# A change to a kernel

A Trainium2 kernel in raw Bass. Each change is traced through the code before it is run; then its result is given, and at the end why.

## The inputs

From the reference program:

~~~python
D_MODEL = 1024
BATCH = 1
SEQ = 256
DEPTH = 2
DEC_BATCH = 8
DEC_SEQ = 4
PAST_LEN = 2048
PAGE_SIZE = 128
D_MIX = D_MODEL
GROUP_W = D_MIX // 4
H_A = 4
HD_A = GROUP_W // H_A
CONV_W = 4
LRU_C = 8.0
H_B = 4
DK_B = GROUP_W // H_B
DV_B = GROUP_W // H_B
H_C = 4
DK_C = GROUP_W // H_C
DV_C = GROUP_W // H_C
H_D = 4
DK_D = GROUP_W // H_D
DV_D = GROUP_W // H_D
CHUNK = 64
ROPE_BASE = 10000.0
D_FF = 2816
N_EXPERTS = 8
TOP_K = 2
D_FF_EXPERT = 1408
N_DENSE = (DEPTH + 1) // 2
N_MOE = DEPTH // 2
ALPHA = (2.0 * DEPTH) ** 0.25
BETA = (8.0 * DEPTH) ** -0.25
LN_EPS = 1e-5
HEAD_EPS = 1e-6
NEG_BIG = -1e30
LB_FLOOR = 1e-30
PROJ_SIZES = (GROUP_W, GROUP_W,
              H_B * DK_B, H_B * DK_B, H_B * DV_B, H_B * DV_B, H_B, H_B,
              H_C * DK_C, H_C * DK_C, H_C * DV_C, H_C * DV_C,
              H_D * DK_D, H_D * DK_D, H_D * DV_D, H_D * DV_D)
D_IN = sum(PROJ_SIZES)
kernel_name = 'hybrid_rglru_mlstm_retnet_hgrn2_decode_step'
~~~

The reference program's inputs, by name, type and shape:

~~~text
x_prompt: float32 [1, 256, 1024]
x_sample: float32 [8, 4, 1024]
state_rglru_h: float32 [2, 8, 256]
state_rglru_conv: float32 [2, 8, 3, 256]
state_mlstm_C: float32 [2, 8, 4, 64, 64]
state_mlstm_n: float32 [2, 8, 4, 64]
state_mlstm_m: float32 [2, 8, 4]
state_ret_S: float32 [2, 8, 4, 64, 64]
state_hgrn_S: float32 [2, 8, 4, 64, 64]
w_in: float32 [2, 1024, 3592]
w_out: float32 [2, 1024, 1024]
ln_mix_g: float32 [2, 1024]
ln_mix_b: float32 [2, 1024]
ln_ffn_g: float32 [2, 1024]
ln_ffn_b: float32 [2, 1024]
conv_w: float32 [2, 4, 256]
conv_b: float32 [2, 256]
lru_wr: float32 [2, 4, 64, 64]
lru_br: float32 [2, 256]
lru_wi: float32 [2, 4, 64, 64]
lru_bi: float32 [2, 256]
lru_lambda: float32 [2, 256]
mlstm_bi: float32 [2, 4]
mlstm_bf: float32 [2, 4]
mlstm_norm_g: float32 [2, 256]
ret_norm_g: float32 [2, 256]
hgrn_lb: float32 [2, 256]
hgrn_norm_g: float32 [2, 256]
ffn_w1: float32 [1, 1024, 2816]
ffn_w3: float32 [1, 1024, 2816]
ffn_w2: float32 [1, 2816, 1024]
moe_router: float32 [1, 1024, 8]
moe_router_b: float32 [1, 8]
moe_w1: float32 [1, 8, 1024, 1408]
moe_w3: float32 [1, 8, 1024, 1408]
moe_w2: float32 [1, 8, 1408, 1024]
~~~

## The kernel

This version passes the check below. Parts that the changes do not touch are left out, as marked.

~~~python
from contextlib import ExitStack
import numpy as np
import concourse.bass as bass
from concourse import mybir
F32 = mybir.dt.float32
U32 = mybir.dt.uint32
ALU = mybir.AluOpType
ACT = mybir.ActivationFunctionType
AX_X = mybir.AxisListType.X
P = 128
D, KT = 1024, 8
SEQ, NB, DSEQ = 256, 8, 4
NS = NB * DSEQ
T = SEQ + NS
DEPTH, GW, NH, HD = 2, 256, 4, 64
PAST = 2048
D_FF, NE, D_FE = 2816, 8, 1408
# ... lines 18 to 21 left out
LN_EPS, HEAD_EPS = 1e-5, 1e-6
VAR_FLOOR = 1e-37
TINY = 2.0 ** -60
WP = 3 + SEQ + NB * (3 + DSEQ)
# ... lines 26 to 29 left out
NEG = -1e30
ORDER = (FD, QD, KB, QB, XA, VB, KC, QC, ID, VC, GA, GD, GC, OB)
N_IN = 2 * len(ORDER)
CAP, NG, GT = 96, 3, 32
HALVES = slice(0, P), slice(P, T)
HALF_OUT, HALF_DOWN = 6, 5
# ... lines 36 to 41 stand in the diff
W3_AT = (2, 3, 4, 5, 6, 7, 8, 15)
STORES = 3 * 2 + 2
HR = P // NH
VEC = {}
# ... lines 46 to 56 left out
early_tables_in tables_in columns_in x_in_0 x_in_1 gate_weights_in levels_zeroed lru_in s0_in prep prep_exp
in_ps in_ev out_ps out_x up_ps up_silu ffn_h down_ps down_x x_ready mixed vm_ready states_stored
gate_ps gate_dv gate_ac lru_ps lru_dv lru_ac hg_ps hg_dv hg_ac ret_ps ret_dv ret_ac ml_ps ml_dv ml_ac
th_ac
# ... lines 61 to 67 stand in the diff
    "gate_ps": "gates gif mcol mb",
    "gate_dv": "gsb lif abs rows mcol",
    "gate_ac": "exp ln rows mb",
    "lru_ps": "gates",
# ... lines 72 to 87 left out
def shape_tables():
    parts, where, at = [], {}, 0
    def put(name, a):
        nonlocal at
        a = np.asarray(a, np.float32)
        full = np.zeros((P,) + a.shape[1:], np.float32)
        full[:a.shape[0]] = a
        flat = full.reshape(P, -1)
        where[name] = (at, a.shape[0], a.shape[1:])
        parts.append(flat)
        at += flat.shape[1]
    r = np.arange(P)
# ... lines 100 to 108 stand in the diff
    pos = np.concatenate([np.arange(SEQ), PAST + np.tile(np.arange(DSEQ), NB)]).astype(np.float32)
    inv = (np.float32(10000.0) ** (-np.arange(half, dtype=np.float32) / np.float32(half))).astype(np.float32)
    ang = (pos[None, :] * inv[:, None]).astype(np.float32)
    rows = r % HD % half
    put("cos", np.cos(ang.astype(np.float64))[rows])
    put("sin", np.sin(ang.astype(np.float64))[rows] * np.where(r % HD < half, -1.0, 1.0)[:, None])
    j = r[:, None]
    i_seq = np.arange(SEQ)[None]
    s_i = np.arange(NS)[None]
    sample_ok = (j < NS) & (j // DSEQ == s_i // DSEQ) & (j <= s_i)
    dist = np.concatenate([i_seq - j, np.arange(P)[None] - j, np.where(sample_ok, s_i - j, -1)], 1)
    put("causal", np.where(dist >= 0, 0.0, NEG))
    lg = np.log1p(-(2.0 ** (-5.0 - np.arange(NH))))
# ... lines 122 to 126 left out
    w[:, 2] = np.exp(lg[None] * (DSEQ - 1 - j % DSEQ))
    put("retkeyw", w * HD ** -0.5)
    head_of = np.stack([r // HD, 2 + r // HD], 1)
    put("retinter", np.exp(lg[head_of][:, :, None] * (1 + np.arange(NS) % DSEQ)))
    put("retstate", np.exp(lg[head_of] * DSEQ))
    put("batchmask", (np.arange(NS)[:, None] // DSEQ == np.arange(NB)[None]))
# ... lines 133 to 136 left out
    lv.append(j == r[None])
    put("levels", np.stack(lv, 1))
    t = np.arange(T)
    start4 = (t >= SEQ) & ((t - SEQ) % DSEQ == 0)
# ... lines 141 to 147 stand in the diff
        def sb(name, shape):
            return ctx.enter_context(nc.sbuf_tensor(name, shape, F32))
        S = {n: ctx.enter_context(nc.semaphore(n)) for n in SEMAPHORES}
        def mark(name, step, l):
# ... lines 152 to 156 left out
            issued[name] += 1
            assert issued[name] == mark(name, step, l)[1], (name, step, l)
            ins.then_inc(S[name], 1)
        loaded = {}
        full = [ctx.enter_context(nc.semaphore(f"slot_full_{i}")) for i in range(11)]
        w1_full = [ctx.enter_context(nc.semaphore(f"w1_full_{k}")) for k in range(4)]
        w3_full = [ctx.enter_context(nc.semaphore(f"w3_full_{k}")) for k in range(4)]
        w2_full = [ctx.enter_context(nc.semaphore(f"w2_full_{j}")) for j in range(NCH)]
        UP = sb("up_slots", [P, 11, 2048])
        OV = sb("overlay", [P, 11264])
        TB = sb("tables", [P, tab.shape[1]])
        X = sb("x", [P, KT, T])[:, :, :]
        CO_ = sb("columns", [P, NCOL])
        OUTC = sb("out_cols", [P, 96])
        MB = sb("mix_or_moe", [P, 8576])
# ... lines 172 to 174 left out
        SM = sb("small", [P, 600])
        LC = sb("layer_consts", [P, 16])
        PS = ctx.enter_context(nc.psum_tensor("ps", [P, 8, 512], F32))
        def tb(name):
            at, rows, shape = where[name]
            n = int(np.prod(shape))
            a = TB[0:rows, at:at + n]
            if len(shape) == 2:
                a = a.rearrange("p (a b) -> p a b", a=shape[0])
            return a
        def cut(buf, at, *shape):
            a = buf[:, at:at + int(np.prod(shape))]
            if len(shape) == 2:
                a = a.rearrange("p (a b) -> p a b", a=shape[0])
            if len(shape) == 3:
                a = a.rearrange("p (a b c) -> p a b c", a=shape[0], b=shape[1])
            if len(shape) == 4:
                a = a.rearrange("p (a b c d) -> p a b c d", a=shape[0], b=shape[1], c=shape[2])
            return a
# ... lines 194 to 201 left out
        ROWS = OV[:, (NPT + KT) * T:11264]
# ... lines 203 to 210 left out
        lg_hg = cut(scr, 9530, 2, T)
        VT = cut(MB, 0, 3, 6 * P)
        KTK = cut(MB, 2304, 2, 3, 2 * P)
        S0 = cut(MB, 3840, 3, 2 * NB * HD)
        WT = cut(MB, 6912, NH, WS)
        UPF = UP[:, :, :].rearrange("p a b -> p (a b)")
        W1 = [UPF[:, D_FE * i:D_FE * (i + 1)] for i in W1_AT]
        W3 = [UPF[:, D_FE * i:D_FE * (i + 1)] for i in W3_AT]
        UPW = UPF[:, 0:16 * D_FE].rearrange("p (s n) -> p s n", n=D_FE)
        W1_PAIR = [UPW[:, W1_AT[k]:W1_AT[k] + 2] for k in range(0, KT, 2)]
        W3_PAIR = [UPW[:, W3_AT[k]:W3_AT[k] + 2] for k in range(0, KT - 2, 2)] + [UPW[:, 8:16:7]]
        W2ALL = cut(OV, 0, FT, D)
        W2 = [W2ALL[:, i] for i in range(FT)]
        W2_PARTS = ((0, 3), (3, 6), (6, 9), (9, FT))
# ... lines 225 to 237 stand in the diff
        GROW = TB[0:NE, free_tb + 3 * D + 2 * T:free_tb + 3 * D + 3 * T]
        vec = {name: VE[:, at:at + n] for name, (at, n) in VEC.items()}
        def slot(s):
            return UP[:, s, :].rearrange("p (k n) -> p k n", k=8)
        def panels(name):
            return [[A[name][l, i] for i in range(A[name].shape[1])] for l in range(A[name].shape[0])]
# ... lines 244 to 249 left out
        rli, rlf, rtmp = ROWS[:, 0:T], ROWS[:, T:2 * T], ROWS[:, 2 * T:3 * T]
# ... lines 251 to 267 left out
        GELU = cut(scr, 7866, 2, T)
        SD_ML, RR_ML = ROWS[:, 0:T], ROWS[:, T:2 * T]
        SD_HG, RR_HG = ROWS[:, 2 * T:3 * T], SM[:, 0:T]
        SD_RET, RR_RET = ROWS[:, 0:T], SM[:, T:2 * T]
        NL = len(LEVELS) + 1
        LG, SEL, PB, GTOK = (SM[:, 24 * i:24 * i + 24].rearrange("p (t e) -> p t e", t=3) for i in range(4))
        TOP = SM[:, 96:120].rearrange("p (t e) -> p t e", t=3)
        EQ = SM[:, 120:168].rearrange("p (n t e) -> p n t e", n=2, t=3)
# ... lines 276 to 284 stand in the diff
        block = ctx.enter_context(nc.Block())
        def level_view(x, s):
            w = SEQ if s >= DSEQ else T
# ... lines 288 to 296 left out
        def _(sp):
            def x_half_in(i):
                k = slice(4 * i, 4 * i + 4)
                sp.dma_start(X[:, k], A["x"].rearrange("p (k t) -> p k t", k=KT)[:, k]).then_inc(S[f"x_in_{i}"], 16)
            def refill(s, key, src, nk=KT):
                loaded[key] = loaded.get(("n", s), 0) + 16
                loaded["n", s] = loaded[key]
                sp.dma_start(UP[:, s, 0:nk * 256], src).then_inc(full[s], 16)
            for l in range(DEPTH):
                if l:
                    sp.wait_ge(*mark("gate_ps", "gates", l - 1))
                sp.dma_start(WG[:, :, :], A["w_gates"][l].rearrange("p (k n) -> p k n", k=KT)).then_inc(S["gate_weights_in"], 16)
                if l == 0:
                    x_half_in(0)
                if l:
                    sp.wait_ge(S["up_ps"], 11)
                for i, tile in enumerate(ORDER):
                    if i >= 2:
                        sp.wait_ge(S["in_ps"], N_IN * l + 2 * i - 2)
                    refill(i % 2, ("in", l, i), w_in[l][i])
                    if l == 0 and i == 0:
                        x_half_in(1)
                        sp.dma_start(TB[:, 0:P], tab[:, 0:P]).then_inc(S["early_tables_in"], 16)
                        sp.dma_start(TB[:, late_tb:], tab[:, late_tb:]).then_inc(S["early_tables_in"], 16)
                    if l == 0 and i == 1:
                        sp.dma_start(TB[:, P:late_tb], tab[:, P:late_tb]).then_inc(S["tables_in"], 16)
                    if i == 6:
                        if l:
                            sp.wait_ge(S["down_ps"], 3)
                        for u in range(3):
                            refill(2 + u, ("out", l, u), w_out[l][u])
                    if i == 12:
                        sp.wait_ge(*mark("ml_ps", "states", l))
                        refill(5, ("out", l, 3), w_out[l][3])
                if l == 0:
                    for n in range(11):
                        if n == 1:
                            sp.wait_ge(*mark("mixed", "B", 0))
                        elif n > 1:
                            sp.wait_ge(S["up_ps"], n - 1)
                        for j, (s, w) in enumerate(zip(UP_SLOTS[n % 2], (f_w1, f_w3))):
                            if n == 0:
                                sp.wait_ge(S["in_ps"], N_IN - 2 + 2 * j)
                            refill(s, ("up", n, j), w[0][n])
                    sp.wait_ge(S["out_ps"], HALF_OUT)
                    for m in range(4):
                        if m > 1:
                            sp.wait_ge(S["down_ps"], m - 1)
                        for j, s in enumerate(DOWN_SLOTS[m % 2]):
                            nk = min(8, 22 - 8 * j)
                            refill(s, ("down", m, j), f_w2[0][m][:, 2048 * j:2048 * j + 256 * nk], nk)
            w1, w3, w2 = (A[n][0] for n in ("moe_w1", "moe_w3", "moe_w2"))
            def up_weights(pairs, sems, w, e, step):
                rows = w[e].rearrange("(p k) n -> p k n", k=KT)
                for i in range(KT // 2):
# ... lines 352 to 357 stand in the diff
                    if e:
                        sp.wait_ge(S["dn_step"], FT * (e - 1) + end)
                    sp.dma_start(W2ALL[:, i:end, :], rows[:, i:end, :]).then_inc(w2_full[j], 16)
            sp.wait_ge(S["in_ps"], 2 * N_IN)
            rows = w1[0].rearrange("(p k) n -> p k n", k=KT)
            for i in range(KT // 2):
                if i == 1:
                    sp.wait_ge(*mark("mixed", "B", 1))
                sp.dma_start(W1_PAIR[i], rows[:, 2 * i:2 * i + 2, :]).then_inc(w1_full[i], 16)
            sp.wait_ge(S["out_ps"], 2 * HALF_OUT)
            up_weights(W3_PAIR, w3_full, w3, 0, S["u3_step"])
            for e in range(1, NE):
                up_weights(W1_PAIR, w1_full, w1, e, S["u1_step"])
                up_weights(W3_PAIR, w3_full, w3, e, S["u3_step"])
# ... lines 372 to 388 stand in the diff
            pool.memset(scr[:, 5562:7866], 0.0).then_inc(S["levels_zeroed"], 1)
            for l in range(DEPTH):
                if l:
                    pool.wait_ge(S["lru_ps"], l)
                    for e in range(NE):
                        pool.dma_start(XG[CAP * e:CAP * e + CAP, :], tab[0:CAP, 0:D]).then_inc(S["xg_zeroed"], 16)
                pool.dma_start(LW[:, :, :, :], A["lru_w"][l].rearrange("p (r a n) -> p r a n", r=2, a=2)).then_inc(S["lru_in"], 16)
                if l:
                    pool.wait_ge(S["states_stored"], 16 * STORES * l)
                for kind in range(3):
                    pool.dma_start(S0[:, kind], A["states"][l, kind]).then_inc(S["s0_in"], 16)
# ... lines 400 to 429 left out
            pool.wait_ge(S["idx_ready"], 1)
            for t in range(3):
                r = P if t < 2 else NS
                for n in range(2):
                    pool.indirect_dma_start(XG, bass.IndirectOffsetOnAxis(ap=SLOT[0:r, n, t:t + 1], axis=0),
                                            XTK[0:r, t, :], None).then_inc(S["x_sent"], 16)
            pool.wait_ge(S["x_sent"], 96)
            def expert_tokens(e):
                src = XG[CAP * e:CAP * e + CAP, :].rearrange("(g t) (q n) -> q t g n", g=NG, q=NCH)
                for q in range(NCH):
                    pool.dma_start(XGT[e % 2][GT * q:GT * q + GT], src[q]).then_inc(S[f"xgt_in_{e % 2}"], 16)
            expert_tokens(0)
            expert_tokens(1)
            for e in range(NE - 2):
                pool.wait_ge(S["xe_done"], e + 1)
# ... lines 445 to 457 stand in the diff
        @block.tensor
        def _(pe):
            def mm(o, lhsT, rhs, start=True, stop=True):
                return pe.matmul(o, lhsT, rhs, start=start, stop=stop)
            def tr(o, src, k):
                return pe.transpose(o, src, ident[0:k, 0:k])
            def mean(q, h, evicted, count):
# ... lines 465 to 468 left out
                mm(PS[:, 6, c], tb("lnmean"), XS[:, c], True, False)
                pe.wait_ge(evicted, count)
                mm(PS[:, 6, c], tb("lnmean"), X[:, 6, c], False, False)
                mm(PS[:, 6, c], tb("lnmean"), X[:, 7, c], False, True).then_inc(S["ln_mean_ps"], 1)
# ... lines 473 to 935 left out
            for t in range(3):
                n = P if t < 2 else NS
                for i in range(t + 1):
                    r = P if i < 2 else NS
                    w = (tb("before") if i == t else onesc)[0:r, 0:n]
# ... lines 941 to 945 left out
            def up_step(e, k, w, sem, step, first_bank):
                if k % 2 == 0:
                    pe.wait_ge(sem[k // 2], 16 * (e + 1))
                for g in range(NG):
                    for j in range(NCH):
# ... lines 951 to 966 stand in the diff
                pe.wait_ge(S["gate_row"], 1)
                for t in range(3):
                    n = P if t < 2 else NS
                    last = tr(PS[0:NE, 0, t * P:t * P + n], GTOK[0:n, t], n)
                last.then_inc(S["d_gate_ps"], 1)
                for e in range(NE):
                    pe.wait_ge(S[f"xgt_in_{e % 2}"], 64 * (e // 2 + 1))
                    pe.sem_inc(S["xe_done"], 1)
                pe.wait_ge(S["xtk_done"], 6)
                for t in range(3):
                    n = P if t < 2 else NS
                    for k in range(KT):
                        last = tr(PS[:, 1 + 2 * t + k // 4, (k % 4) * P:(k % 4) * P + n], XTK[0:n, t, k::KT], n)
                last.then_inc(S["d_x_ps"], 1)
                pe.wait_ge(S["d_x"], 1)
                for e in range(NE):
                    if e:
                        pe.wait_ge(S["moe_h"], FT * e)
                    mm(PS[:, 0, 0:T], ident[0:NE, e:e + 1].to_broadcast([NE, P]), GROW).then_inc(S["d_gate_ps"], 1)
# ... lines 986 to 988 left out
                    for i in range(FT):
                        if i >= 2:
                            pe.wait_ge(S["moe_h"], FT * e + i - 1)
                        for half, w in enumerate((W1, W3)):
                            for k in range(KT):
                                last = mm(PS[:, 1 + 2 * (i % 2) + half, 0:T], w[k][:, i::FT], X[:, k],
                                          k == 0, k == KT - 1)
                        last.then_inc(S["d_up"], 1)
                    pe.wait_ge(S["d_up"], FT * e + FT)
                    pe.sem_inc(S["u1_step"], KT)
# ... lines 999 to 1010 stand in the diff
                pe.wait_ge(S["d_ye"], 1 + KT * NE)
                for t in range(3):
                    n = P if t < 2 else NS
                    for k in range(KT):
                        last = tr(PS[0:n, 2 * t + k // 4, (k % 4) * P:(k % 4) * P + P], YE[:, k, t * P:t * P + n], P)
                last.then_inc(S["d_dn"], 1)
            with pe.Else():
                pe.wait_ge(S["xtk_done"], 6)
                pe.wait_ge(S["idx_ready"], 1)
                for e in range(NE):
                    a, b = (0, 3) if e % 2 == 0 else (3, 0)
                    pe.wait_ge(S["xe_done"], e + 1)
                    if e:
                        pe.wait_ge(S["moe_h"], NG * e)
                    for k in range(KT):
                        up_step(e, k, W1, w1_full, S["u1_step"], a)
                    for k in range(KT):
                        if k == 0 and e >= 2:
                            pe.wait_ge(S["y_ev"], NG * (e - 1))
                        up_step(e, k, W3, w3_full, S["u3_step"], b)
# ... lines 1031 to 1037 stand in the diff
                return act.activation(o, i, fn, **kw)
            act.wait_ge(S["prep"], 1)
            f(N0S[:, 0:4], N0S[:, 0:4], ACT.Exp).then_inc(S["prep_exp"], 1)
            act.wait_ge(S["prep"], 2)
            f(N0S[:, 40:44], N0S[:, 40:44], ACT.Exp).then_inc(S["prep_exp"], 1)
            def sqrt_ready():
                f(N0S[:, 63:64], onesc[:, 0:1], ACT.Sqrt)
            def squares(q, h):
                for i in range(2):
                    act.wait_ge(S["ln_xc"], 4 * q + 2 * h + i + 1)
                    f(SQS[q][:, 4 * i:4 * i + 4, HALVES[h]], X[:, 4 * i:4 * i + 4, HALVES[h]], ACT.Square
                      ).then_inc(S["ln_sq"], 1)
            def shifts(q, l, h, b):
                c = HALVES[h]
                act.wait_ge(S["ln_var_ps"], 2 * q + h + 1)
                f(SDEV[:, c], PS[:, 7, c], ACT.Sqrt, bias=LN_EPS).then_inc(S["ln_sd"], 1)
# ... lines 1054 to 1057 left out
            def mix(l):
# ... lines 1059 to 1062 left out
                def tile(i):
                    n = ORDER[i // 2] + i % 2
                    act.wait_ge(S["in_ps"], N_IN * l + i + 1)
                    f(proj[:, n], PS[:, i % 2, 0:T], ACT.Copy).then_inc(S["in_ev"], 1)
# ... lines 1067 to 1129 left out
                for name, g, dst in (("lru_br", 2, r_), ("lru_bi", 4, ig_)):
                    for p in range(2):
                        last = f(dst[:, p, 0:WC], PS[:, g + p, 0:WC], ACT.Tanh, scale=0.5,
                                 bias=vec[name][:, 2 * l + p:2 * l + p + 1])
# ... lines 1134 to 1218 left out
            with act.If(dense):
                for e in range(NE):
                    for i in range(FT):
                        act.wait_ge(S["d_up"], FT * e + i + 1)
                        if e or i >= 2:
# ... lines 1224 to 1230 stand in the diff
                    for g in range(NG):
                        f(HID[e % 2][:, g], PS[:, 3 * (e % 2) + g, 0:CH], ACT.Silu).then_inc(S["moe_s"], 1)
                def rows_out(e):
                    act.wait_ge(S["dn_step"], FT * (e + 1))
                    if e:
                        act.wait_ge(S["y_sent"], 64 * e)
                    for g in range(NG):
                        f(YB[:, g], PS[:, 3 * ((e + 1) % 2) + g, 0:CO], ACT.Copy).then_inc(S["y_ev"], 1)
                    act.wait_ge(S["y_ev"], NG * (e + 1))
                    dst = YG[CAP * e:CAP * e + CAP, :].rearrange("(g t) (c n) -> c t g n", g=NG, c=NCH)
                    for c in range(NCH):
                        act.dma_start(dst[c], YB[GT * c:GT * c + GT, :, :]).then_inc(S["y_sent"], 16)
                silu(0)
# ... lines 1244 to 1257 stand in the diff
            def link(ins):
                chain[0] += 1
                ins.then_inc(S["dve_chain"], 1)
                v.wait_ge(S["dve_chain"], chain[0])
            def sig(ins, s, n):
                ins.then_inc(s, 1)
                v.wait_ge(s, n)
            tt, ts, stt, cp = v.tensor_tensor, v.tensor_scalar, v.scalar_tensor_tensor, v.tensor_copy
            M, AD, SU, MX, MN = ALU.mult, ALU.add, ALU.subtract, ALU.max, ALU.min
# ... lines 1267 to 1302 left out
            def residual(m, c, bank, evicted):
                x2 = X[:, 2 * m:2 * m + 2, c]
                stt(x2, x2, ALPHA, PS[:, bank:bank + 2, c], M, AD).then_inc(evicted, 1)
# ... lines 1306 to 1316 left out
            def center(q, h):
# ... lines 1318 to 1320 left out
                for i in range(2):
                    x4 = X[:, 4 * i:4 * i + 4, c]
                    tt(x4, x4, PS[:, 6, c].unsqueeze(1).to_broadcast([P, 4, n]), SU).then_inc(S["ln_xc"], 1)
# ... lines 1324 to 1328 left out
            def scale(q, l, h, g):
# ... lines 1330 to 1336 left out
            def mix(l):
# ... lines 1338 to 1346 left out
                def gate_bias():
                    need("gate_ps", "gif")
                    ts(rli, PS[:, 4, 0:T], GB[:, 0, l:l + 1], None, AD)
                    end_wait(ts(rlf, PS[:, 5, 0:T], GB[:, 1, l:l + 1], None, AD), "gate_dv", "lif")
                    end(stt(rtmp, rlf, -1.0, rlf, M, MX), "gate_dv", "abs")
                def gate_rows():
# ... lines 1353 to 1359 stand in the diff
                    link(tt(rlf[:, SEQ:T:DSEQ], rli[:, SEQ:T:DSEQ], N0S[:, 48:56], MX))
                    link(v.tensor_tensor_scan(rm, rtmp, rlf, 0.0, AD, MX))
                    cp(M1[:, 0:1], rm[:, SEQ - 1:SEQ])
                    cp(M1[:, 1:1 + NB], rm[:, SEQ + DSEQ - 1:T:DSEQ])
                    tt(rli, rli, rb, SU)
                    link(tt(rb, rb, rm, SU))
                    m0b = M0[:, l, :].unsqueeze(2).to_broadcast([P, NB, DSEQ])
                    tt(risc.rearrange(four, b=NB), rb[:, SEQ:T].rearrange(four, b=NB), m0b, AD)
                    ts(rtmp[:, 0:SEQ], rli[:, 0:SEQ], rb[:, SEQ - 1:SEQ], None, AD)
                    aend = rb[:, SEQ + DSEQ - 1:T:DSEQ].unsqueeze(2).to_broadcast([P, NB, DSEQ])
                    end(tt(rtmp[:, SEQ:T].rearrange(four, b=NB), rli[:, SEQ:T].rearrange(four, b=NB), aend, AD),
                        "gate_dv", "rows")
                def gate_cols():
                    need("gate_ps", "mcol")
                    cp(mcol[:, 0:2], PS[:, 6, 0:16].rearrange("p (t k h) -> p t k h", t=2, k=2))
                    end_wait(cp(mcol[0:NS, 2], PS[0:NS, 6, 16:24].rearrange("p (k h) -> p k h", k=2)), "gate_dv", "mcol")
# ... lines 1376 to 1651 left out
                end_wait(cp(SC0[:, :, :], PS[:, 4, 0:P].rearrange("p (a v) -> p a v", a=2)), "hg_dv", "c0")
# ... lines 1653 to 1696 left out
            for l in range(DEPTH):
# ... lines 1698 to 1718 left out
                if l == 0:
# ... lines 1720 to 1740 left out
                    scale(1, 0, 0, "ln_ffn_g")
                    down_part(5, 3, second, 4)
                    v.wait_ge(S["down_x"], HALF_DOWN)
                    center(1, 1)
# ... lines 1745 to 1751 stand in the diff
            for t in range(3):
                last = v.max(TOP[:, t], LG[:, t])
            link(last)
# ... lines 1755 to 1757 left out
            link(cp(CHOICE, TOPI[:, :, 0:2].rearrange("p t n -> p n t")))
            iota = tb("iota8").unsqueeze(1).to_broadcast([P, 3, NE])
            for n in range(2):
                last = tt(EQ[:, n], iota, CHOICE[:, n].unsqueeze(2).to_broadcast([P, 3, NE]), ALU.is_equal)
            link(last)
            sig(tt(SEL, EQ[:, 0], EQ[:, 1], AD), S["sel_done"], 1)
# ... lines 1764 to 1771 left out
            link(v.tensor_reduce(ROW, PICK, AX_X, AD))
            tt(SLOT[:, 0], ROW[:, 0], ROW[:, 1], MN)
            tt(SLOT[:, 1], ROW[:, 0], ROW[:, 1], MX).then_inc(S["idx_ready"], 1)
            link(v.tensor_reduce(ZSUM[0:1, 0:1], PS[0:1, 1, 0:NE], AX_X, MX))
            sig(ts(FLAG[:, :], ZSUM[0:1, 0:1], float(CAP), None, ALU.is_gt), S["flag_ready"], 1)
            v.wait_ge(S["gate_exp"], 1)
            link(ts(G1, E2, 1.0, None, AD))
            link(v.reciprocal(G1, G1))
            tt(FIRST, ROW[:, 0], ROW[:, 1], ALU.is_lt)
            link(tt(G2, G1, E2, M))
            link(tt(GDIF, G1, G2, SU))
# ... lines 1783 to 1788 stand in the diff
                link(tt(GTOK, EQ[:, 0], G1.unsqueeze(2).to_broadcast([P, 3, NE]), M))
                link(tt(SEL, EQ[:, 1], G2.unsqueeze(2).to_broadcast([P, 3, NE]), M))
                tt(GTOK, GTOK, SEL, AD).then_inc(S["gate_row"], 1)
                v.wait_ge(S["d_gate_ps"], 1)
                v.wait_ge(S["x_sent"], 96)
                link(cp(GROW, PS[0:NE, 0, 0:T]))
                v.wait_ge(S["d_x_ps"], 1)
                ts(YE, X, ALPHA, None, M).then_inc(S["d_ye"], 1)
                v.wait_ge(S["d_ye"], 1)
                for t in range(3):
                    n = P if t < 2 else NS
                    for i in range(2):
                        last = cp(X[:, 4 * i:4 * i + 4, t * P:t * P + n],
                                  PS[:, 1 + 2 * t + i, :].rearrange("p (k t) -> p k t", k=4)[:, :, 0:n])
                last.then_inc(S["d_x"], 1)
                for e in range(NE):
                    v.wait_ge(S["d_gate_ps"], e + 2)
                    for i in range(FT):
                        v.wait_ge(S["moe_s"], FT * e + i + 1)
                        h = sil_d[:, i % 2]
                        link(tt(h, h, PS[:, 2 + 2 * (i % 2), 0:T], M))
                        tt(hid_d[:, i], h, PS[:, 0, 0:T], M).then_inc(S["moe_h"], 1)
# ... lines 1811 to 1815 left out
                v.wait_ge(S["glo_in"], 48)
                for t in range(3):
                    n = P if t < 2 else NS
                    v.wait_ge(S[f"ghi_in_{t}"], 16)
# ... lines 1820 to 1827 stand in the diff
                def tokens(e):
                    v.wait_ge(S[f"xgt_in_{e % 2}"], 64 * (e // 2 + 1))
                    if e >= 2:
                        v.wait_ge(S["u3_step"], KT * (e - 1))
                    for g in range(NG):
                        last = v.transpose(XE[e % 2][:, :, GT * g:GT * g + GT],
                                           XGT[e % 2][:, g].rearrange("p (n k) -> p k n", k=KT))
                    last.then_inc(S["xe_done"], 1)
                def hidden(e):
                    v.wait_ge(S["u3_step"], KT * (e + 1))
                    for g in range(NG):
                        v.wait_ge(S["moe_s"], NG * e + g + 1)
                        h = HID[e % 2][:, g]
                        tt(h, h, PS[:, 3 * ((e + 1) % 2) + g, 0:CH], M).then_inc(S["moe_h"], 1)
                def hidden_cols(e):
                    if e:
                        v.wait_ge(S["dn_step"], FT * e)
                    for g in range(NG):
                        v.wait_ge(S["moe_h"], NG * e + g + 1)
                        v.transpose(HT[:, g], HID[e % 2][:, g].rearrange("p (q i) -> p i q", i=FT)).then_inc(S["ht_done"], 1)
                tokens(0)
                v.wait_ge(S["x_sent"], 96)
                link(ts(XTK, XTK, ALPHA, None, M))
                for e in range(NE):
                    if e:
# ... lines 1853 to 1880 stand in the diff
    l, d, _ = w.shape
    out = np.empty((l, len(starts), P, d // P * width), np.float32)
    for i, c in enumerate(starts):
        out[:, i] = w[:, :, c:c + width].reshape(l, d // P, P, width).transpose(0, 2, 1, 3).reshape(l, P, -1)
    return out
def _arrays(a):
    x = np.concatenate([a["x_prompt"].reshape(SEQ, D), a["x_sample"].reshape(NS, D)], 0)
    arrays = {"x": x.T.reshape(KT, P, T).transpose(1, 0, 2).reshape(P, KT * T)}
    bias = np.zeros((P, 2, DEPTH), np.float32)
    bias[0:P:HR, 0], bias[0:P:HR, 1] = a["mlstm_bi"].T, a["mlstm_bf"].T
# ... lines 1891 to 1919 left out
def _results(r):
    c = r["columns"].transpose(0, 2, 1)
    def rows(at, shape):
# ... lines 1923 to 1935 left out
def kernel(**inputs):
# ... lines 1937 to 1943 left out
    tables, where = shape_tables()
    arrays["in_shape_tables"] = tables
    tab = nc.dram_tensor("in_shape_tables", tables.shape, F32, kind="ExternalInput").ap()
# ... lines 1947 to 1950 left out
~~~

## The check

Each version is built for the chip and then run in the instruction-level simulator with its race detector on. The run must end, and the outputs must be finite and agree with the reference within bounds. A version can fail by a data race, a semaphore race, a deadlock, NaN or inf, wrong values, a read of memory that it has not written, or a refusal by the build. The simulator fills memory that was never written with NaN and refuses most reads of bytes that still belong to an earlier tile. The race detector takes semaphore waits and drains, with what follows from them, as order. Queue order serves between TensorE's matmuls and transposes, except in the row-tile case below; on another engine it does not order a compute instruction's write after an earlier compute instruction's read, whatever the distance. It also counts as data races, when nothing orders them, two engines on one PSUM bank and 32-partition quadrant, reads included; two matmuls from different row tiles of one tiling mode into one bank and quadrant; and two Pool instructions in which different Q7 cores both read or both write the same 16 partitions, the cores being counted from each operand's start partition. A wait on an engine's compute instruction covers its earlier compute instructions. Most reads of SBUF or PSUM bytes last written under another tensor's name are refused, padding included.

## Change 1, to the kernel above

~~~diff
--- before.py
+++ after.py
@@ -36,6 +36,7 @@
 NCH = 4
 CH, CO = D_FE // NCH, D // NCH
 FT = D_FE // P
+SLOT_AT = (((6, 0), (7, 0), (6, T)), ((6, P), (7, P), (7, T)), ((6, SEQ), (7, SEQ), (6, T + P)))
 UP_SLOTS = ((0, 1), (6, 7))
 DOWN_SLOTS = ((2, 3, 4), (8, 9, 10))
 W1_AT = (0, 1, 9, 10, 11, 12, 13, 14)
@@ -61,7 +62,7 @@
 x_sum ln_mean_ps ln_sq ln_fold ln_var_ps ln_xc ln_sd ln_xn z_xc dve_chain
 y_stored logits_ps xtk_ps xtk_done flag_ready lg_ready xg_zeroed lg_read sel_done pos_ps
 idx_ready gate_exp x_sent xgt_in_0 xgt_in_1 xe_done d_x d_x_ps u1_step u3_step ht_done dn_step
-moe_s moe_h y_ev y_sent glo_in ghi_in_0 ghi_in_1 ghi_in_2 ln_rows_in z_sq z_sd y_rows gate_row d_up
+moe_s moe_h y_ev y_last y_sent gh_ready gh_ps gt_ready comb_ps base_ready sample_in z_total zs_ps glo_in ghi_in_0 ghi_in_1 ghi_in_2 ln_rows_in z_sq z_sd y_rows gate_row d_up
 d_dn d_ye d_gate_ps
 """.split()
 STEPS = {
@@ -100,9 +101,9 @@
     put("ident", np.eye(P))
     put("iota8", np.ones((P, 1)) * np.arange(NE)[None])
     put("slot0", np.ones((P, 1)) * (CAP * np.arange(NE))[None])
-    put("before", r[:, None] < r[None])
     put("ones", np.ones((P, P)))
     put("lnmean", np.full((P, P), 1.0 / D))
+    put("before", r[:, None] < r[None])
     put("headmean", (r[:, None] // HD == r[None] // HD) / HD)
     half = HD // 2
     put("swap", r[:, None] == (r[None] // HD) * HD + (r[None] % HD + half) % HD)
@@ -141,7 +142,8 @@
     put("gatesel", (r % 32)[:, None, None] == np.where(r % 32 == 0, r // 32, -NH)[None, None] + NH * np.arange(2)[None, :, None])
     put("keep128", np.ones((P, 1)) * (1.0 - (start4 | (t == 0) | (t == P)))[None])
     put("keep256", np.ones((P, 1)) * (1.0 - (start4 | (t == 0)))[None])
-    put("negstart", np.ones((P, 1)) * np.where(start4, NEG, 0.0)[None])
+    put("lastslot", np.ones((P, 1)) * (CAP * (NE - 1) + np.arange(CAP))[None])
+    put("tokmean", (r[:, None] % GT == r[None] % GT) / D)
     return np.ascontiguousarray(np.concatenate(parts, 1)), where
 def decoder_kernel(nc, A, out, tab, where):
     with ExitStack() as ctx:
@@ -225,13 +227,17 @@
         XE = [cut(MB, 768 * i, KT, CAP) for i in range(2)]
         XGT = [cut(MB, 1536 + 768 * i, NG, D // NCH) for i in range(2)]
         HID = [cut(MB, 3584 + NG * CH * i, NG, CH) for i in range(2)]
-        free_tb, late_tb = where["headmean"][0], where["gatesel"][0]
-        XTK = cut(TB, free_tb, 3, D)
-        YB = cut(TB, free_tb + 3 * D, NG, CO)
+        free_tb, late_tb = where["before"][0], where["gatesel"][0]
+        XTK = cut(TB, free_tb + NG * CO, 3, D)
+        YB = cut(TB, free_tb, NG, CO)
         HT = cut(TB, free_tb + 3 * D + NG * CO, NG, FT, GT)
-        GLO = cut(UPF, 9 * D_FE, 3, D)
-        GHI = cut(UPF, 9 * D_FE + 3 * D, 3, D)
-        LNROWS = cut(UPF, 9 * D_FE + 6 * D, 2, D)
+        GLO, GHI = cut(OV, 0, 3, D), cut(OV, 3 * D, 3, D)
+        LNROWS, LNLAST = cut(OV, 6 * D, 2, D), cut(OV, 8 * D, 2, CO)
+        ZLAST = OV[:, 8 * D + 2 * CO:8 * D + 3 * CO]
+        W2LAST = [UPF[:, 9 * D_FE + D * i:9 * D_FE + D * i + D] for i in range(8)]
+        W2LAST += [UPF[:, 0:D], UPF[:, D:2 * D], W2[FT - 1]]
+        GH = cut(MB, 2 * KT * CAP, 3, NG, NCH * GT)
+        GTR = cut(MB, 0, NG, T)
         hid_d = cut(MB, 3584, FT, T)
         sil_d = cut(TB, free_tb + 3 * D, 2, T)
         YE = cut(TB, free_tb, KT, T)
@@ -276,9 +282,9 @@
         PICK = SM[:, 168:216].rearrange("p (n t e) -> p n t e", n=2, t=3)
         CHOICE, ROW = (SM[:, at:at + 6].rearrange("p (n t) -> p n t", n=2) for at in (216, 222))
         E2, G1, G2, FIRST, GDIF, GLOW, GHIGH = (SM[:, 228 + 3 * i:231 + 3 * i] for i in range(7))
-        ZSUM, ZMEAN, ZSQ, ZSD = (SM[:, 249 + 3 * i:252 + 3 * i] for i in range(4))
+        ZSUM, ZMEAN, ZSQ, ZSD, HIGH, GEARLY = (SM[:, 249 + 3 * i:252 + 3 * i] for i in range(6))
         TOPI = ctx.enter_context(nc.sbuf_tensor("top_index", [P, 3, 8], U32))
-        SLOT = ctx.enter_context(nc.sbuf_tensor("slot_index", [P, 2, 3], U32))
+        SLOT = ctx.enter_context(nc.sbuf_tensor("slot_index", [P, 3, 3], U32))
         FLAG = ctx.enter_context(nc.sbuf_tensor("dense_flag", [1, 1], mybir.dt.int32))
         XG = nc.dram_tensor("expert_tokens", (NE * CAP, D), F32, kind="Internal").ap()
         YG = nc.dram_tensor("expert_rows", (NE * CAP, D), F32, kind="Internal").ap()
@@ -352,6 +358,18 @@
                     if e:
                         sp.wait_ge(step, KT * (e - 1) + 2 * i + 2)
                     sp.dma_start(pairs[i], rows[:, 2 * i:2 * i + 2, :]).then_inc(sems[i], 16)
+            def last_down_weights():
+                rows = w2[NE - 1].rearrange("(p i) d -> p i d", i=FT)
+                wide = UPF[:, 9 * D_FE:9 * D_FE + 8 * D].rearrange("p (i d) -> p i d", d=D)
+                pair = UPF[:, 0:2 * D].rearrange("p (i d) -> p i d", d=D)
+                sp.wait_ge(S["u1_step"], KT * NE)
+                for j in range(2):
+                    sp.dma_start(wide[:, 3 * j:3 * j + 3], rows[:, 3 * j:3 * j + 3, :]).then_inc(w2_full[j], 16)
+                sp.dma_start(wide[:, 6:8], rows[:, 6:8, :]).then_inc(w2_full[2], 16)
+                sp.dma_start(pair[:, 0:1], rows[:, 8:9, :]).then_inc(w2_full[2], 16)
+                sp.dma_start(pair[:, 1:2], rows[:, 9:10, :]).then_inc(w2_full[3], 16)
+                sp.wait_ge(S["dn_step"], FT * (NE - 1))
+                sp.dma_start(W2ALL[:, FT - 1:FT], rows[:, FT - 1:FT, :]).then_inc(w2_full[3], 16)
             def down_weights(e):
                 rows = w2[e].rearrange("(p i) d -> p i d", i=FT)
                 for j, (i, end) in enumerate(W2_PARTS):
@@ -372,17 +390,21 @@
                 if e == 1:
                     sp.wait_ge(S["x_ready"], 6 * KT)
                 down_weights(e - 1)
-            down_weights(NE - 1)
-            sp.wait_ge(S["u1_step"], KT * NE)
+            last_down_weights()
+            sp.wait_ge(S["dn_step"], FT * (NE - 1))
             for i, name in enumerate(("ln_ffn_g", "ln_ffn_b")):
                 sp.dma_start(LNROWS[:, i], A[name][1:2, :].to_broadcast([P, D])).then_inc(S["ln_rows_in"], 16)
+                for c in range(NCH):
+                    sp.dma_start(LNLAST[GT * c:GT * c + GT, i], A[name][1:2, CO * c:CO * c + CO].to_broadcast([GT, CO])
+                                 ).then_inc(S["ln_rows_in"], 16)
+            sp.wait_ge(S["base_ready"], 1)
+            for c in range(NCH):
+                sp.dma_start(ZLAST[GT * c:GT * c + GT, :], XTK[0:NS, 2, CO * c:CO * c + CO]).then_inc(S["sample_in"], 16)
             yp = out["y_prompt"].rearrange("a (t p) d -> (a t) p d", p=P)
             for t in range(2):
                 sp.wait_ge(S["y_rows"], t + 1)
                 sp.dma_start(yp[t], XTK[:, t]).then_inc(S["y_stored"], 16)
-            sp.wait_ge(S["y_rows"], 3)
-            sp.dma_start(out["y_sample"].rearrange("b t d -> (b t) d"), XTK[0:NS, 2]).then_inc(S["y_stored"], 16)
-            sp.wait_ge(S["y_stored"], 48)
+            sp.wait_ge(S["y_stored"], 16 * (2 + NCH))
         @block.gpsimd
         def _(pool):
             pool.dma_start(CO_[:, :], A["columns"]).then_inc(S["columns_in"], 16)
@@ -445,13 +467,12 @@
                 expert_tokens(e + 2)
             def rows_back(n, t, sem):
                 r = P if t < 2 else NS
-                pool.indirect_dma_start((GLO, GHI)[n][0:r, t, :], None, YG[0:CAP * (NE - 1 + n), :],
-                                        bass.IndirectOffsetOnAxis(ap=SLOT[0:r, n, t:t + 1], axis=0)).then_inc(sem, 16)
-            pool.wait_ge(S["u1_step"], KT * NE)
+                pool.indirect_dma_start((GLO, GHI)[n][0:r, t, :], None, YG[0:CAP * (NE - 1), :],
+                                        bass.IndirectOffsetOnAxis(ap=SLOT[0:r, 2 * n, t:t + 1], axis=0)).then_inc(sem, 16)
+            pool.wait_ge(S["idx_ready"], 2)
             pool.wait_ge(S["y_sent"], 64 * (NE - 1))
             for t in range(3):
                 rows_back(0, t, S["glo_in"])
-            pool.wait_ge(S["y_sent"], 64 * NE)
             for t in range(3):
                 rows_back(1, t, S[f"ghi_in_{t}"])
             pool.wait_ge(S["states_stored"], 16 * DEPTH * STORES)
@@ -951,16 +972,44 @@
                         last = mm(PS[GT * j:GT * j + GT, first_bank + g, 0:CH], XE[e % 2][:, k, GT * g:GT * g + GT],
                                   w[k][:, CH * j:CH * j + CH], k == 0, k == KT - 1)
                 last.then_inc(step, 1)
+            def w2_part(e, j):
+                return w2_full[j], 16 * (e + 1) + (16 if e == NE - 1 and j >= 2 else 0)
             def down(e, first_bank):
+                w2 = W2LAST if e == NE - 1 else W2
                 pe.wait_ge(S["ht_done"], NG * (e + 1))
                 for i in range(FT):
                     if i % 3 == 0:
-                        pe.wait_ge(w2_full[i // 3], 16 * (e + 1))
+                        pe.wait_ge(*w2_part(e, i // 3))
                     for g in range(NG):
                         for c in range(NCH):
                             last = mm(PS[GT * c:GT * c + GT, first_bank + g, 0:CO], HT[:, g, i],
-                                      W2[i][:, CO * c:CO * c + CO], i == 0, i == FT - 1)
+                                      w2[i][:, CO * c:CO * c + CO], i == 0, i == FT - 1)
                     last.then_inc(S["dn_step"], 1)
+            def last_slots():
+                pe.wait_ge(S["gh_ready"], 1)
+                for t in range(3):
+                    n = P if t < 2 else NS
+                    for g in range(NG):
+                        bank, at = SLOT_AT[t][g]
+                        last = tr(PS[:, bank, at:at + n], GH[0:n, t, g], n)
+                last.then_inc(S["gh_ps"], 1)
+            def last_rows():
+                pe.wait_ge(S["gt_ready"], 1)
+                pe.wait_ge(S["y_ev"], NG * (NE - 1))
+                pe.wait_ge(S["y_last"], NG)
+                for t, chunks in ((0, (range(NCH),)), (1, ((0, 2), (1, 3)))):
+                    for some in chunks:
+                        for g in range(NG):
+                            for c in some:
+                                r = slice(GT * c, GT * c + GT)
+                                o = PS[:, 3 + c, 0:CO] if t == 0 else PS[:, c // 2, CO * (c % 2):CO * (c % 2) + CO]
+                                last = mm(o, GTR[r, g, t * P:t * P + P], YB[r, g], g == 0, g == NG - 1)
+                    last.then_inc(S["comb_ps"], 1)
+                for g in range(NG):
+                    for c in range(NCH):
+                        r = slice(GT * c, GT * c + GT)
+                        last = mm(PS[r, 7, 0:CO], GTR[r, g, SEQ:T], YB[r, g], g == 0, g == NG - 1)
+                last.then_inc(S["comb_ps"], 1)
             pe.wait_ge(S["flag_ready"], 1)
             dense = pe.value_load(FLAG[0:1, 0:1], min_val=0, max_val=1)
             with pe.If(dense):
@@ -999,12 +1048,13 @@
                     pe.sem_inc(S["u3_step"], KT)
                     pe.wait_ge(S["moe_h"], FT * e + FT)
                     for j in range(NCH):
-                        pe.wait_ge(w2_full[j], 16 * (e + 1))
+                        pe.wait_ge(*w2_part(e, j))
+                    w2 = W2LAST if e == NE - 1 else W2
                     for m in range(KT):
                         if m >= 2 or e:
                             pe.wait_ge(S["d_ye"], 1 + KT * e + max(m - 1, 0))
                         for i in range(FT):
-                            last = mm(PS[:, 5 + m % 2, 0:T], W2[i][:, m * P:m * P + P], hid_d[:, i], i == 0, i == FT - 1)
+                            last = mm(PS[:, 5 + m % 2, 0:T], w2[i][:, m * P:m * P + P], hid_d[:, i], i == 0, i == FT - 1)
                         last.then_inc(S["d_dn"], 1)
                     pe.wait_ge(S["d_dn"], KT * e + KT)
                     pe.sem_inc(S["dn_step"], FT)
@@ -1031,7 +1081,12 @@
                     if e:
                         pe.wait_ge(S["moe_s"], NG * (e + 1))
                         down(e - 1, a)
+                last_slots()
                 down(NE - 1, 0)
+                last_rows()
+            for i, col in enumerate((ZSUM, ZSQ)):
+                pe.wait_ge(S["z_total"], i + 1)
+                mm(PS[:, 7, CO + i:CO + i + 1], tb("tokmean"), col[:, 2:3]).then_inc(S["zs_ps"], 1)
         @block.scalar
         def _(act):
             def f(o, i, fn, **kw):
@@ -1224,7 +1279,7 @@
                             act.wait_ge(S["moe_h"], FT * e + max(i - 1, 0))
                         f(sil_d[:, i % 2], PS[:, 1 + 2 * (i % 2), 0:T], ACT.Silu).then_inc(S["moe_s"], 1)
                 act.wait_ge(S["d_ye"], 1 + KT * NE)
-                act.sem_inc(S["y_sent"], 64 * NE)
+                act.sem_inc(S["y_sent"], 64 * (NE - 1))
             with act.Else():
                 def silu(e):
                     act.wait_ge(S["u1_step"], KT * (e + 1))
@@ -1244,14 +1299,24 @@
                 for e in range(1, NE):
                     silu(e)
                     rows_out(e - 1)
-                rows_out(NE - 1)
-            for t in range(3):
-                n = P if t < 2 else NS
+                sqrt_ready()
+                act.wait_ge(S["dn_step"], FT * NE)
+                act.wait_ge(S["y_sent"], 64 * (NE - 1))
+                for g in (0, 2):
+                    f(YB[:, g], PS[:, g, 0:CO], ACT.Copy).then_inc(S["y_last"], 1)
+            for t in range(2):
                 act.wait_ge(S["z_xc"], t + 1)
-                f(GHI[0:n, t], XTK[0:n, t], ACT.Square, bias=ZMEAN[0:n, t:t + 1], accum_out=ZSQ[0:n, t:t + 1]
-                  ).then_inc(S["z_sq"], 1)
+                f(GHI[:, t], XTK[:, t], ACT.Square, bias=ZMEAN[:, t:t + 1], accum_out=ZSQ[:, t:t + 1]).then_inc(S["z_sq"], 1)
                 act.wait_ge(S["z_sq"], t + 1)
-                f(ZSD[0:n, t:t + 1], ZSQ[0:n, t:t + 1], ACT.Sqrt, scale=1.0 / D, bias=LN_EPS).then_inc(S["z_sd"], 1)
+                f(ZSD[:, t:t + 1], ZSQ[:, t:t + 1], ACT.Sqrt, scale=1.0 / D, bias=LN_EPS).then_inc(S["z_sd"], 1)
+            act.wait_ge(S["z_xc"], 3)
+            f(GHI[:, 2, 0:CO], ZLAST, ACT.Square, bias=ZMEAN[:, 2:3], accum_out=ZSQ[:, 2:3]).then_inc(S["z_total"], 1)
+            act.wait_ge(S["zs_ps"], 2)
+            f(ZSD[:, 2:3], PS[:, 7, CO + 1:CO + 2], ACT.Sqrt, bias=LN_EPS).then_inc(S["z_sd"], 1)
+            act.wait_ge(S["y_rows"], 3)
+            ys = out["y_sample"].rearrange("b t d -> (b t) d")
+            for c in range(NCH):
+                act.dma_start(ys[:, CO * c:CO * c + CO], ZLAST[GT * c:GT * c + GT, :]).then_inc(S["y_stored"], 16)
         @block.vector
         def _(v):
             chain = [0]
@@ -1353,7 +1418,8 @@
                     need("gate_ac", "ln")
                     link(stt(rlf, rlf, 0.0, rtmp, MN, SU))
                     v.tensor_tensor_scan(rb, tb("keep256"), rlf, 0.0, M, AD)
-                    tt(rtmp, rlf, tb("negstart"), AD)
+                    link(cp(rtmp, rlf))
+                    link(v.memset(rtmp[:, SEQ:T:DSEQ], NEG))
                     link(tt(N0S[:, 48:56], rlf[:, SEQ:T:DSEQ], M0[:, l, :], AD))
                     link(cp(rlf, rli))
                 def gate_maxima():
@@ -1745,7 +1811,7 @@
                     fold_squares(1, 1)
                     scale(1, 0, 1, "ln_ffn_g")
             v.wait_ge(S["x_ready"], 6 * KT)
-            link(v.memset(SM[:, 0:264], 0.0))
+            link(v.memset(SM[:, 0:267], 0.0))
             v.wait_ge(S["logits_ps"], 1)
             tt(LG[:, 0:2], PS[:, 0:2, 0:NE], RB[:, :].unsqueeze(1).to_broadcast([P, 2, NE]), AD)
             sig(tt(LG[0:NS, 2], PS[0:NS, 7, 0:NE], RB[0:NS, :], AD), S["lg_read"], 1)
@@ -1783,6 +1849,10 @@
             link(tt(GDIF, GDIF, FIRST, M))
             tt(GLOW, G2, GDIF, AD)
             link(tt(GHIGH, G1, GDIF, SU))
+            link(tt(HIGH, ROW[:, 0], ROW[:, 1], MX))
+            ts(SLOT[:, 2], HIGH, CAP * (NE - 1) - 1.0, None, MN).then_inc(S["idx_ready"], 1)
+            link(ts(GEARLY, HIGH, CAP * (NE - 1) - 0.5, None, ALU.is_lt))
+            link(tt(GEARLY, GEARLY, GHIGH, M))
             dense = v.value_load(FLAG[0:1, 0:1], min_val=0, max_val=1)
             before = chain[0]
             with v.If(dense):
@@ -1820,8 +1890,12 @@
                     for i in range(2):
                         last = cp(XTK[0:n, t, 512 * i:512 * i + 512], PS[0:n, 2 * t + i, :])
                     link(last)
-                    link(v.tensor_reduce(ZSUM[0:n, t:t + 1], XTK[0:n, t], AX_X, AD))
-                    sig(ts(ZMEAN[0:n, t:t + 1], ZSUM[0:n, t:t + 1], -1.0 / D, None, M), S["z_xc"], t + 1)
+                v.sem_inc(S["base_ready"], 1)
+                for t in range(2):
+                    link(v.tensor_reduce(ZSUM[:, t:t + 1], XTK[:, t], AX_X, AD))
+                    sig(ts(ZMEAN[:, t:t + 1], ZSUM[:, t:t + 1], -1.0 / D, None, M), S["z_xc"], t + 1)
+                v.wait_ge(S["sample_in"], 16 * NCH)
+                v.tensor_reduce(ZSUM[:, 2:3], ZLAST, AX_X, AD).then_inc(S["z_total"], 1)
                 ahead = chain[0]
             with v.Else():
                 chain[0] = before
@@ -1853,28 +1927,62 @@
                         hidden_cols(e - 1)
                     if e + 1 < NE:
                         tokens(e + 1)
+                    else:
+                        slots = tb("lastslot").rearrange("p (g s) -> p g s", g=NG).unsqueeze(2).to_broadcast([P, NG, NCH, GT])
+                        for t in range(3):
+                            last = ts(GH[:, t].rearrange("p g (c s) -> p g c s", c=NCH), slots, HIGH[:, t:t + 1],
+                                      GHIGH[:, t:t + 1], ALU.is_equal, M)
+                        last.then_inc(S["gh_ready"], 1)
                     hidden(e)
                 hidden_cols(NE - 1)
+                v.wait_ge(S["gh_ps"], 1)
+                cp(GTR[:, 0], PS[:, 6, 0:T])
+                cp(GTR[:, 1], PS[:, 7, 0:T])
+                for t in range(3):
+                    bank, at = SLOT_AT[t][2]
+                    n = P if t < 2 else NS
+                    last = cp(GTR[:, 2, t * P:t * P + n], PS[:, bank, at:at + n])
+                last.then_inc(S["gt_ready"], 1)
                 v.wait_ge(S["glo_in"], 48)
                 for t in range(3):
                     n = P if t < 2 else NS
                     last = stt(XTK[0:n, t], GLO[0:n, t], GLOW[0:n, t:t + 1], XTK[0:n, t], M, AD)
                 link(last)
-                for t in range(3):
+                for t in (2, 0, 1):
                     n = P if t < 2 else NS
                     v.wait_ge(S[f"ghi_in_{t}"], 16)
-                    link(stt(XTK[0:n, t], GHI[0:n, t], GHIGH[0:n, t:t + 1], XTK[0:n, t], M, AD,
-                             accum_out=ZSUM[0:n, t:t + 1]))
-                    sig(ts(ZMEAN[0:n, t:t + 1], ZSUM[0:n, t:t + 1], -1.0 / D, None, M), S["z_xc"], t + 1)
+                    last = stt(XTK[0:n, t], GHI[0:n, t], GEARLY[0:n, t:t + 1], XTK[0:n, t], M, AD)
+                    if t == 2:
+                        last.then_inc(S["base_ready"], 1)
+                link(last)
+                v.wait_ge(S["dn_step"], FT * NE)
+                cp(YB[:, 1], PS[:, 1, 0:CO]).then_inc(S["y_last"], 1)
+                for t, late in enumerate((PS[:, 3:7, 0:CO], PS[:, 0:2, :])):
+                    z = XTK[:, t].rearrange("p (b n) -> p b n", b=late.shape[1])
+                    v.wait_ge(S["comb_ps"], t + 1)
+                    link(stt(z, late, 1.0, z, M, AD, accum_out=ZSUM[:, t:t + 1]))
+                    sig(ts(ZMEAN[:, t:t + 1], ZSUM[:, t:t + 1], -1.0 / D, None, M), S["z_xc"], t + 1)
+                v.wait_ge(S["comb_ps"], 3)
+                v.wait_ge(S["sample_in"], 16 * NCH)
+                stt(ZLAST, PS[:, 7, 0:CO], 1.0, ZLAST, M, AD, accum_out=ZSUM[:, 2:3]).then_inc(S["z_total"], 1)
                 v.sem_inc(S["dve_chain"], ahead - chain[0])
                 chain[0] = ahead
-            v.wait_ge(S["ln_rows_in"], 32)
-            for t in range(3):
-                n = P if t < 2 else NS
+            v.wait_ge(S["ln_rows_in"], 32 * (1 + NCH))
+            for t in range(2):
+                v.wait_ge(S["z_sq"], t + 1)
+                link(stt(XTK[:, t], XTK[:, t], ZMEAN[:, t:t + 1], LNROWS[:, 0], AD, M))
+                if t == 0:
+                    v.wait_ge(S["zs_ps"], 1)
+                    sig(ts(ZMEAN[:, 2:3], PS[:, 7, CO:CO + 1], -1.0, None, M), S["z_xc"], 3)
+            for t in range(2):
                 v.wait_ge(S["z_sd"], t + 1)
-                v.reciprocal(ZSD[0:n, t:t + 1], ZSD[0:n, t:t + 1])
-                link(stt(XTK[0:n, t], XTK[0:n, t], ZMEAN[0:n, t:t + 1], LNROWS[0:n, 0], AD, M))
-                stt(XTK[0:n, t], XTK[0:n, t], ZSD[0:n, t:t + 1], LNROWS[0:n, 1], M, AD).then_inc(S["y_rows"], 1)
+                link(v.reciprocal(ZSD[:, t:t + 1], ZSD[:, t:t + 1]))
+                stt(XTK[:, t], XTK[:, t], ZSD[:, t:t + 1], LNROWS[:, 1], M, AD).then_inc(S["y_rows"], 1)
+            v.wait_ge(S["z_total"], 2)
+            link(stt(ZLAST, ZLAST, ZMEAN[:, 2:3], LNLAST[:, 0], AD, M))
+            v.wait_ge(S["z_sd"], 3)
+            link(v.reciprocal(ZSD[:, 2:3], ZSD[:, 2:3]))
+            stt(ZLAST, ZLAST, ZSD[:, 2:3], LNLAST[:, 1], M, AD).then_inc(S["y_rows"], 1)
 def _rows(a):
     return np.asarray(a, np.float32).reshape(-1, P).T
 def _panels(w, starts, width=256):
~~~

### Trace

1. Hunks in order.
- `SLOT_AT` places nine transposes in PSUM banks 6 and 7. New semaphores include `y_last`, `gh_ready`, `gh_ps`, `gt_ready`, `comb_ps`, `base_ready`, `sample_in`, `z_total` and `zs_ps`.
- Table `before` moves behind `lnmean`; `negstart` gives way to `lastslot` (96) and `tokmean` (128).
- `free_tb` becomes `where["before"][0]`; YB is at +0 and XTK at +768. GLO, GHI, LNROWS, LNLAST and ZLAST move to OV. W2LAST 0..9 lie in UPF, GH and GTR in MB.
- SM gains HIGH and GEARLY; SLOT becomes [P,3,3].
- SP: `last_down_weights` replaces `down_weights(NE - 1)`, plus new row loads and copies from XTK into ZLAST.
- Pool: both gathers wait `y_sent` 448.
- PE: `w2_part`, `last_slots`, `last_rows`, and two tokmean matmuls.
- ACT and DVE: new tails; `negstart` becomes a copy and a memset.

2. Table addresses. ident 128, iota8 8, slot0 8, ones 128 and lnmean 128 put `before` at 400. YB is 400..1168, XTK 1168..4240, HT 4240..5296. YB covers `before`, but the first `rows_out` waits `dn_step` 11. That comes from PE after its `before` matmuls, so the overwrite is ordered. Whether `lastslot` lies above 5296 depends on widths in left-out lines.

3. Gate rows. `link(cp(rtmp, rlf))`, then `link(v.memset(rtmp[:, SEQ:T:DSEQ], NEG))`. The eight starts get exactly -1e30 where the old sum gave about the same. Both are linked before the scan.

4. Are HIGH and GEARLY initialised and ordered? SM 264..267 is inside the widened memset. HIGH is linked, SLOT[:,2] is clamped to 671, and `idx_ready` reaches 2 before Pool reads it. A low slot belongs to expert 6 or less, so YG[0:672] covers it on the sparse path.

5. OV reuse. GLO and GHI take 0..6144, LNROWS 6144..8192, LNLAST 8192..8704, ZLAST 8704..8960; W2[10] is 10240..11264. Pool's `y_sent` 448 follows ACT's `dn_step` 77, so all of expert 6's W2 has been read. SP waits `dn_step` 77 as well. The areas are disjoint and free.

6. UPF reuse. W2LAST 0..7 is 12672..20864, inside W1 slots 9..14 (12672..21120); 8 and 9 are 0..2048, inside W1 slots 0 and 1. `sp.wait_ge(S["u1_step"], KT * NE)` means 64: every W1 matmul of expert 7 is finished. The bytes are safe.

7. Counts on `w2_full`. Experts 0..6 bring each to 112. The last expert adds 16, 16, 32, 32, giving 128, 128, 144, 144. `w2_part(7, j)` asks for 128, 128, 144, 144. The totals agree.

8. Can the wait for expert 6 be met by expert 7's increments? SP's order near the end is: W1 of expert 7, W3 of expert 7, `down_weights(6)`, `last_down_weights()`. For j = 0, `down_weights(6)` waits `dn_step` 55 + 3 = 58, then issues a DMA adding 16 to `w2_full[0]`, from 96 to 112. The fourth part waits 66, the end of `down(5)`.
Next SP waits only `u1_step` 64. PE's trip e = 7 runs eight W1 `up_step`s (u1_step 57..64), then W3, then `down(6, 3)`, whose first weight wait is `w2_full[0] >= 112`. So `u1_step` 64 comes before PE has waited on any expert 6 W2 DMA.

9. Does anything else make expert 6's DMA complete before expert 7's is issued? The W1 steps wait on `w1_full`, loaded by earlier DMAs, and SP never waits on `w2_full`. The removed `down_weights(NE - 1)` waited `dn_step` 66 + end, which PE reached only after its 112 wait passed. The new function keeps such a wait (77) only for its final piece.
Two DMAs can therefore be in flight on `w2_full[0]`, both counting from 96. The Trainium skill's DMA page says that completion is not FIFO per issuing engine, and that two DMAs sharing one semaphore let a later one's early engine increments fill an earlier one's count. Ten increments of expert 6 and six of expert 7 make 112, and PE then reads W2[0] before all of it has landed. `w2_full[1]`, `[2]` and `[3]` have the same hole for their 112 waits. Long matmul time in between makes an actual stale read unlikely but orders nothing.

10. GH at MB 1536..2688 overlays XGT. `tokens(7)` read XGT[1] on DVE. `hidden_cols(6)` then waits `moe_h` 19..21, and these come from DVE instructions after `tokens(7)`; a wait on them covers the earlier transposes. The write is ordered.

11. GTR at MB 0..864 overlays XE. DVE waits `gh_ps`, which comes from PE behind all of expert 7's up matmuls. SLOT_AT ranges end at 448 in bank 6 and 416 in bank 7, with no overlap.

12. YB at the end. ACT waits `y_sent` 448. DVE's copy of group 1 follows `glo_in`, hence Pool's same wait. ACT reads banks 0 and 2 and DVE bank 1, so no bank is shared.

13. `last_rows`, t = 0: c = 0..3 are row tiles 0, 32, 64, 96 into banks 3, 4, 5, 6, each its own bank. For t = 1 the bank is c // 2. The chunk (0, 2) writes banks 0 and 1, then (1, 3) writes banks 0 and 1 again at column 256. The last matmul of c = 0 and the first of c = 1 are different row tiles into all quadrants of bank 0, with only c = 2's matmul between and no wait. Queue order does not serve across row tiles, so this is a second fault, a PSUM conflict. It is met later, after `down(7)`.

14. The sample group writes PS[r, 7] with each c in its own quadrant, so it is clean. `z_total` 1 comes from DVE; ACT's increment follows `z_xc` 3, which follows `zs_ps` 1, so the two stay ordered.

15. Dense path. GROW is at free_tb + 3648..3936 and XTK now ends at free_tb + 3840. `cp(GROW, ...)` precedes `v.wait_ge(S["d_x_ps"], 1)`, so XTK[0:8, 2, 832:1024] can be overwritten while PE transposes it. This matters only if an expert exceeds 96 tokens; the average is 72.

16. Ranking. The shared count on `w2_full` is met first, in `down(6)`, on every sparse schedule. The row-tile conflict in bank 0 follows, and the GROW overlap needs the dense branch. The forecast is a semaphore race, with the PSUM conflict as the nearest alternative should same-queue DMA increments be taken as ordered.

Verdict before the run: it fails with a semaphore race (chance of passing: 10 in 100).

### Result

The version failed with a semaphore race.

~~~text
SemaphoreRace: PE (I-8075) waits for semaphore $217 w2_full_0 >= 112, which can be met by SP (I-342) (incremented it to 112) and also by SP (I-350) (incremented it to 128): on hardware the wait may pass after either.
~~~

## Trying a fix

Steps 8 and 9 found it: I-8075 is `down(6, 3)` waiting `w2_full_0 >= 112`; I-342 loads expert 6, I-350 expert 7 (128). SP must see 112 on all four semaphores before loading expert 7. Steps 13 and 15 are mended too: bank order, GROW.

~~~diff
--- before.py
+++ after.py
@@ -364,4 +364,6 @@
                 pair = UPF[:, 0:2 * D].rearrange("p (i d) -> p i d", d=D)
                 sp.wait_ge(S["u1_step"], KT * NE)
+                for sem in w2_full:
+                    sp.wait_ge(sem, 16 * (NE - 1))
                 for j in range(2):
                     sp.dma_start(wide[:, 3 * j:3 * j + 3], rows[:, 3 * j:3 * j + 3, :]).then_inc(w2_full[j], 16)
@@ -999,5 +1001,7 @@
                 pe.wait_ge(S["y_last"], NG)
                 for t, chunks in ((0, (range(NCH),)), (1, ((0, 2), (1, 3)))):
-                    for some in chunks:
+                    for i, some in enumerate(chunks):
+                        if i:
+                            pe.wait_ge(S["comb_ps"], 2)
                         for g in range(NG):
                             for c in some:
@@ -1005,5 +1009,5 @@
                                 o = PS[:, 3 + c, 0:CO] if t == 0 else PS[:, c // 2, CO * (c % 2):CO * (c % 2) + CO]
                                 last = mm(o, GTR[r, g, t * P:t * P + P], YB[r, g], g == 0, g == NG - 1)
-                    last.then_inc(S["comb_ps"], 1)
+                        last.then_inc(S["comb_ps"], 1)
                 for g in range(NG):
                     for c in range(NCH):
@@ -1862,6 +1866,6 @@
                 v.wait_ge(S["d_gate_ps"], 1)
                 v.wait_ge(S["x_sent"], 96)
+                v.wait_ge(S["d_x_ps"], 1)
                 link(cp(GROW, PS[0:NE, 0, 0:T]))
-                v.wait_ge(S["d_x_ps"], 1)
                 ts(YE, X, ALPHA, None, M).then_inc(S["d_ye"], 1)
                 v.wait_ge(S["d_ye"], 1)
@@ -1960,8 +1964,8 @@
                 for t, late in enumerate((PS[:, 3:7, 0:CO], PS[:, 0:2, :])):
                     z = XTK[:, t].rearrange("p (b n) -> p b n", b=late.shape[1])
-                    v.wait_ge(S["comb_ps"], t + 1)
+                    v.wait_ge(S["comb_ps"], 2 * t + 1)
                     link(stt(z, late, 1.0, z, M, AD, accum_out=ZSUM[:, t:t + 1]))
                     sig(ts(ZMEAN[:, t:t + 1], ZSUM[:, t:t + 1], -1.0 / D, None, M), S["z_xc"], t + 1)
-                v.wait_ge(S["comb_ps"], 3)
+                v.wait_ge(S["comb_ps"], 4)
                 v.wait_ge(S["sample_in"], 16 * NCH)
                 stt(ZLAST, PS[:, 7, 0:CO], 1.0, ZLAST, M, AD, accum_out=ZSUM[:, 2:3]).then_inc(S["z_total"], 1)
~~~

Expert 7's increments now follow all those that PE's 112 waits count. SP waits only on loads already issued, so no cycle arises. `comb_ps` becomes 1 for the first half, 2 and 3 for the two chunks, 4 for the samples; DVE waits 1, 3 and 4. PE reaches 2 by its own matmuls. GROW waits for transposes that do not need it. The main remaining risk is the table layout in left-out lines, which outweighs the count changes. Chance of passing: 83 in 100.

The patched version passed the check.

The pass confirms that the reported race is gone; the patched version was not run on a chip. The patch cures it and gives up overlap of expert 6's final down loads with expert 7's first. "SP must see 112 on all four semaphores" is too strong: each load needs only that count on its own semaphore, or an order after PE's 112 wait on it, so waits just before each part would do. The `comb_ps` and GROW hunks, never run alone, are not proven.

## Why change 1 failed

An increment that a wait does not count is safe when it is ordered after that wait, or after the increments the wait counted. Before the change, `down_weights(NE - 1)` supplied the first order: its `dn_step` waits (69 for the first part) came from PE after PE's own wait. The semaphore rule on the Trainium skill's DMA page applies to a chip too, which could read stale W2 in `down(6)`; that is not run.

The trace in hindsight. Steps 8 and 9 decided it, and they hold. The result settles `w2_full[0]` only; the same hole on the other three follows from the code. The row-tile conflict of step 13 was not reported, but the lines bear it out, and the patched version puts a wait on `comb_ps` between the two chunks. Step 15 recounts correctly: GROW at `free_tb` + 3648..3936 meets XTK ending at `free_tb` + 3840. The patched version copies GROW only after `d_x_ps`. Its pass does not show that either fault would have been reported without these mends, nor whether the dense branch ran. Step 2 left the end of the tables open on left-out lines.

To carry over. When a DMA is issued earlier by replacing its consumer-progress wait, check whether the old wait also proved that the previous DMA on the same semaphore had been waited for. If it did, and the later DMA stays on that semaphore with the wait unchanged, the new order must put the later DMA's increments after that wait, or after the increments that the wait counted. With neither, both can be in flight and the lower threshold can be met by either.
